# A change to a kernel

A Trainium2 kernel in Tile. Each change is traced through the code before it is run; then its result is given, and at the end why.

## The inputs

From the reference program:

~~~python
D_MODEL = 1024
BATCH = 1
SEQ = 1024
DEPTH = 2
N_MIXERS = 2
N_S5_LAYERS = (DEPTH + 1) // 2
N_ATTN_LAYERS = DEPTH // 2
N_META = 16
GRID_W = 64
HEAD_DIM = 64
N_Q_HEADS = D_MODEL // HEAD_DIM
N_KV_HEADS = N_Q_HEADS // 4
Q_PER_KV = N_Q_HEADS // N_KV_HEADS
QKV_WIDTH = (N_Q_HEADS + 2 * N_KV_HEADS) * HEAD_DIM
QUERY_BLOCK = 128
ROPE_THETA = 10000.0
ROPE_AXIS_DIM = HEAD_DIM // 2
QK_EPS = 1e-6
S5_GROUP_CH = 16
S5_GROUPS = D_MODEL // S5_GROUP_CH
S5_STATE = 64
S5_DT_MIN = 1e-3
S5_DT_MAX = 1e-1
D_FF = -(-8 * D_MODEL // (3 * 256)) * 256
LN_EPS = 1e-5
DEEPNORM_ALPHA = (2.0 * DEPTH) ** 0.25
DEEPNORM_BETA = (8.0 * DEPTH) ** -0.25
kernel_name = "hybrid_s5_gqa_deepnorm_encoder"
~~~

The reference program's inputs, by name, type and shape:

~~~text
x: float32 [1, 1024, 1024]
meta_tokens: float32 [16, 1024]
s5_lambda_re: float32 [1, 2, 64, 64]
s5_lambda_im: float32 [1, 2, 64, 64]
s5_log_dt: float32 [1, 2, 64]
s5_b_re: float32 [1, 2, 64, 64, 16]
s5_b_im: float32 [1, 2, 64, 64, 16]
s5_c_re: float32 [1, 2, 64, 16, 64]
s5_c_im: float32 [1, 2, 64, 16, 64]
s5_d: float32 [1, 1024]
s5_w_glu: float32 [1, 1024, 1024]
s5_w_out: float32 [1, 1024, 1024]
attn_w_qkv: float32 [1, 1024, 1536]
attn_q_gain: float32 [1, 64]
attn_k_gain: float32 [1, 64]
attn_w_out: float32 [1, 1024, 1024]
ffn_w_gate: float32 [2, 1024, 2816]
ffn_w_up: float32 [2, 1024, 2816]
ffn_w_down: float32 [2, 2816, 1024]
ln_gain: float32 [2, 2, 1024]
ln_bias: float32 [2, 2, 1024]
~~~

## The kernel

This version passes the check below. Parts that the changes do not touch are left out, as marked.

~~~python
import math
from contextlib import ExitStack
import concourse.bass as bass
import concourse.tile as tile
from concourse import mybir
from concourse._compat import with_exitstack
from concourse.masks import make_identity
FP32 = mybir.dt.float32
FP32R = mybir.dt.float32r
INT32 = mybir.dt.int32
ACTF = mybir.ActivationFunctionType
ALU = mybir.AluOpType
PSUM = bass.MemoryType.PSUM
L = 1040
D = 1024
# ... lines 16 to 25 stand in the diff
def bc(ap, dim, n):
    a = ap.unsqueeze(dim)
    shape = list(a.shape)
    shape[dim] = n
    return a.to_broadcast(shape)
class Pools:
    def __init__(self, tc):
        self.tc = tc
        self.open = {}
    def __call__(self, name, bufs=1, **kw):
        cm = self.tc.tile_pool(name=name, bufs=bufs, **kw)
        p = cm.__enter__()
        self.open[name] = cm
        return p
    def close(self, *names):
        for n in names:
            self.open.pop(n).__exit__(None, None, None)
    def close_all(self):
        for n in list(self.open)[::-1]:
            self.close(n)
def exp_parts(nc, pool, x, shape, name):
    V = nc.vector
    magic = 1.5 * 2.0 ** 23
    n = pool.tile(shape, FP32, name=name + "n")
    f = pool.tile(shape, FP32, name=name + "f")
    q = pool.tile(shape, FP32, name=name + "q")
    i2 = pool.tile(shape, INT32, name=name + "i")
    e = pool.tile(shape, FP32, name=name + "e")
    em = pool.tile(shape, FP32, name=name + "m")
    p2 = i2.bitcast(FP32)
    ts, stt = V.tensor_scalar, V.scalar_tensor_tensor
    M, AD, SU = ALU.mult, ALU.add, ALU.subtract
    ops = [
        lambda: ts(out=x, in0=x, scalar1=-87.0, scalar2=88.0, op0=ALU.max, op1=ALU.min),
        lambda: ts(out=n, in0=x, scalar1=1.0 / math.log(2.0), scalar2=magic, op0=M, op1=AD),
        lambda: ts(out=n, in0=n, scalar1=magic, scalar2=None, op0=SU),
        lambda: stt(out=f, in0=n, scalar=-0.693359375, in1=x, op0=M, op1=AD),
        lambda: stt(out=f, in0=n, scalar=2.12194440054690583e-4, in1=f, op0=M, op1=AD),
        lambda: ts(out=i2, in0=n, scalar1=127.0, scalar2=2.0 ** 23, op0=AD, op1=M),
        lambda: ts(out=q, in0=f, scalar1=1.0 / 5040.0, scalar2=None, op0=M),
    ]
    for c in (720.0, 120.0, 24.0, 6.0, 2.0, 1.0):
        ops.append(lambda c=c: stt(out=q, in0=q, scalar=1.0 / c, in1=f, op0=AD, op1=M))
    ops += [
        lambda: stt(out=e, in0=q, scalar=1.0, in1=p2, op0=AD, op1=M),
        lambda: V.tensor_tensor(out=q, in0=q, in1=p2, op=M),
        lambda: stt(out=em, in0=p2, scalar=1.0, in1=q, op0=SU, op1=AD),
    ]
    return (e, em), ops
def split_const(x, bits, n):
    out = []
    for _ in range(n - 1):
        m, e = math.frexp(x)
        c = math.ldexp(math.floor(m * 2 ** bits), e - bits)
        out.append(c)
        x -= c
    out.append(x)
    return out
def cmul(nc, out_r, out_i, ar, ai, br, bi, t1, t2, eng=None):
    V = eng or nc.vector
    V.tensor_tensor(out=t1, in0=ar, in1=br, op=ALU.mult)
    V.tensor_tensor(out=t2, in0=ai, in1=bi, op=ALU.mult)
    V.tensor_tensor(out=out_r, in0=t1, in1=t2, op=ALU.subtract)
    V.tensor_tensor(out=t1, in0=ar, in1=bi, op=ALU.mult)
    V.tensor_tensor(out=t2, in0=ai, in1=br, op=ALU.mult)
# ... lines 91 to 103 stand in the diff
    U = Uv(acc)
    tab = P("s5_tab")
    tab2 = P("s5_tab2")
    gp = P("s5_g", bufs=2)
    pw_p = P("s5_pw")
    xin = P("s5_xin", bufs=2)
    p1 = P("s5_in")
    xg_p = P("s5_xg")
    pc = P("s5_pc")
    ldt = pc.tile([64, 2], FP32, name="ldt")
    lre3 = pc.tile([64, 2, 64], FP32, name="lre")
    lim3 = pc.tile([64, 2, 64], FP32, name="lim")
    nc.sync.dma_start(out=lre3, in_=a["s5_lambda_re"][0].rearrange("d g p -> g d p"))
    nc.sync.dma_start(out=lim3, in_=a["s5_lambda_im"][0].rearrange("d g p -> g d p"))
    with nc.allow_non_contiguous_dma(reason="small"):
        nc.scalar.dma_start(out=ldt, in_=a["s5_log_dt"][0].rearrange("d g -> g d"))
    dsr = p1.tile([64, CH], FP32, name="dsr")
    def load_param(x):
        r = p1.tile([128, 2048], FP32, tag="raw", name="raw_" + x)
        for i, part in enumerate(("re", "im")):
            h, src = r[64 * i:64 * i + 64], a[f"s5_{x}_{part}"][0]
            if x == "b":
                nc.sync.dma_start(out=h.rearrange("g (d x) -> g d x", d=2), in_=src.rearrange("d g p c -> g d (p c)"))
            else:
                for d in range(2):
                    nc.sync.dma_start(out=h.rearrange("g (c d p) -> g c d p", c=CH, d=2)[:, :, d, :], in_=src[d])
        return r
    XK = {}
    def load_x(q):
        XK[q] = xin.tile([128, T, 256], FP32, tag="XK", name="XK")
        cs = slice(256 * q, 256 * q + 256)
        nc.sync.dma_start(out=XK[q][2:], in_=a["x"][0, 0:1008, cs].rearrange("(k t) d -> k t d", t=T))
        nc.sync.dma_start(out=XK[q][0:2], in_=a["meta_tokens"][:, cs].rearrange("(k t) d -> k t d", t=T))
    XT = xg_p.tile([128, T, CH], FP32, name="XT")
    load_x(0)
    raw_b = load_param("b")
    load_x(1)
    for k in range(2):
        nc.sync.dma_start(out=XT[64 * k:64 * k + 64],
                          in_=a["x"][0, 1008 + T * k:1008 + T * k + T, :].rearrange("t (g c) -> g t c", c=CH))
    def xg_copy(p, n):
        XG = xg_p.tile([128, 4 * n, T, CH], FP32, tag=f"XG{n}", name="XG", bufs=1 if n > 1 else 2)
        src = XK[p // 4][:, :, 64 * (p % 4):64 * (p % 4) + 64 * n]
        A.copy(out=XG, in_=src.rearrange("k t (g c) -> k g t c", c=CH))
        return XG
    def x_main(p, XG):
        b = bank()
        for j in range(4):
            transpose(b[:, 128 * j:128 * j + 128], XG[:, j].rearrange("k t c -> k (t c)"))
        A.copy(out=U[:, 4 * p:4 * p + 4, 0:128], in_=b.rearrange("p (g k) -> p g k", g=4))
    def x_tail():
        b = bank()
        transpose(b[:, :128], XT.rearrange("p t c -> p (t c)"))
        A.copy(out=U[:, :, 128:130], in_=b[:, :128].rearrange("p (k g) -> p g k", k=2))
    def param_T(x, raw):
        PT = tab.tile([128, 2, G, CH], FP32, name=x + "T")
        for h in range(4):
            b = bank()
            for c4 in range(4):
                c = 4 * h + c4
                transpose(b[:, c4 * 128:c4 * 128 + 128], raw[:, c::CH] if x == "b" else raw[:, c * 128:c * 128 + 128])
            A.copy(out=PT[:, :, :, 4 * h:4 * h + 4], in_=b.rearrange("p (c i g) -> p i g c", c=4, g=G))
        return PT[:, 0], PT[:, 1]
    load_x(2)
    raw_c = load_param("c")
    nc.sync.dma_start(out=dsr, in_=a["s5_d"][0].rearrange("(g c) -> g c", c=CH))
    load_x(3)
    A.preload_act_table_set("silu_and_others")
    shp = [64, 128]
    magic = 1.5 * 2.0 ** 23
    t = {n: pc.tile(shp, FP32, name=n) for n in
         ("xr", "th", "kk", "sn", "sh", "cm", "nr", "t1", "t2", "rden")}
    lre = lre3.rearrange("g d p -> g (d p)")
    lim = lim3.rearrange("g d p -> g (d p)")
    dt_, ops = exp_parts(nc, pc, ldt, [64, 2], "dt")
    for o in ops:
        o()
    for src, dst in ((lre3, t["xr"]), (lim3, t["th"])):
        V.tensor_tensor(out=dst.rearrange("g (d p) -> g d p", d=2), in0=src, in1=bc(dt_[0], 2, 64), op=ALU.mult)
    (mag, em), ops = exp_parts(nc, pc, t["xr"], shp, "mg")
    th, kk = t["th"], t["kk"]
    red = [
        lambda: V.tensor_scalar(out=kk, in0=th, scalar1=1.0 / (2.0 * math.pi), scalar2=magic, op0=ALU.mult, op1=ALU.add),
        lambda: V.tensor_scalar(out=kk, in0=kk, scalar1=magic, scalar2=None, op0=ALU.subtract),
    ]
    for c in split_const(2.0 * math.pi, 9, 4):
        red.append(lambda c=c: V.scalar_tensor_tensor(out=th, in0=kk, scalar=-c, in1=th, op0=ALU.mult, op1=ALU.add))
    red.append(lambda: V.tensor_scalar(out=th, in0=th, scalar1=-3.1415925, scalar2=3.1415925, op0=ALU.max, op1=ALU.min))
    red.append(lambda: A.activation(out=t["sh"], in_=th, func=ACTF.Sin, scale=0.5))
    red.append(lambda: A.activation(out=t["sn"], in_=th, func=ACTF.Sin))
    red.append(lambda: V.tensor_tensor(out=t["t1"], in0=lre, in1=lre, op=ALU.mult))
    red.append(lambda: V.tensor_tensor(out=t["t2"], in0=lim, in1=lim, op=ALU.mult))
    red.append(lambda: V.tensor_tensor(out=t["t1"], in0=t["t1"], in1=t["t2"], op=ALU.add))
    red.append(lambda: V.reciprocal(out=t["rden"], in_=t["t1"]))
    XG0 = xg_copy(0, 4)
    for i in range(max(len(red), len(ops))):
        for lst in (red, ops):
            if i < len(lst):
                lst[i]()
    for p in range(4):
        x_main(p, XG0[:, 4 * p:4 * p + 4])
    AC = pc.tile([64, 4, 128], FP32, name="AC")
    cm, nr, sh, sn, t1, t2, rden = (t[n] for n in ("cm", "nr", "sh", "sn", "t1", "t2", "rden"))
    V.scalar_tensor_tensor(out=cm, in0=sh, scalar=-2.0, in1=sh, op0=ALU.mult, op1=ALU.mult)
    V.tensor_tensor(out=AC[:, 1], in0=mag, in1=sn, op=ALU.mult)
    V.scalar_tensor_tensor(out=nr, in0=cm, scalar=1.0, in1=em, op0=ALU.add, op1=ALU.mult)
    V.tensor_tensor(out=nr, in0=nr, in1=cm, op=ALU.add)
    V.tensor_scalar(out=AC[:, 0], in0=nr, scalar1=1.0, scalar2=None, op0=ALU.add)
    u1 = pc.tile(shp, FP32, name="u1")
    u2 = pc.tile(shp, FP32, name="u2")
    V.tensor_tensor(out=t1, in0=nr, in1=lre, op=ALU.mult)
    V.tensor_tensor(out=t2, in0=AC[:, 1], in1=lim, op=ALU.mult)
    V.tensor_tensor(out=u1, in0=AC[:, 1], in1=lre, op=ALU.mult)
    V.tensor_tensor(out=u2, in0=nr, in1=lim, op=ALU.mult)
    V.tensor_tensor(out=t1, in0=t1, in1=t2, op=ALU.add)
    V.tensor_tensor(out=u1, in0=u1, in1=u2, op=ALU.subtract)
    V.tensor_tensor(out=AC[:, 2], in0=t1, in1=rden, op=ALU.mult)
    V.tensor_tensor(out=AC[:, 3], in0=u1, in1=rden, op=ALU.mult)
    acT = pw_p.tile([128, 4, G], FP32, name="acT")
    b = bank()
    for k in range(4):
        transpose(b[:, k * 64:k * 64 + 64], AC[:, k, :])
    Br, Bi = param_T("b", raw_b)
    x_tail()
    Hs = tab2.tile([128, G, CH], FP32, name="Hs")
    PO.tensor_tensor(out=Hs, in0=Br, in1=Bi, op=ALU.add)
    w1 = pw_p.tile([128, 512], FP32, name="w1")
    w2 = pw_p.tile([128, 512], FP32, name="w2")
    PW = pw_p.tile([128, 2, 9, G], FP32, name="PW")
    PO.memset(PW[:, 0, 0], 1.0)
    PO.memset(PW[:, 1, 0], 0.0)
    V.tensor_copy(out=PW[:, :, 1], in_=b[:, :128].rearrange("p (k g) -> p k g", k=2))
    A.copy(out=acT, in_=b[:, :256].rearrange("p (k g) -> p k g", k=4))
    P.close("s5_pc")
    XG1 = xg_copy(4, 4)
    for p in range(4):
        x_main(4 + p, XG1[:, 4 * p:4 * p + 4])
    for n in (1, 2, 4):
        s1 = w1[:, :n * G].rearrange("p (n g) -> p n g", g=G)
        s2 = w2[:, :n * G].rearrange("p (n g) -> p n g", g=G)
# ... lines 244 to 250 stand in the diff
        parts = [(rs, src[rs, 0, sl], src[rs, 1, sl]) for rs, sl in ((fw, sf), (bw, sb))]
        for rs, re, im in parts:
            eng.tensor_tensor(out=dst[1][rs], in0=re, in1=im, op=ALU.add)
            eng.tensor_tensor(out=dst[2][rs], in0=im if sign > 0 else re, in1=re if sign > 0 else im, op=ALU.subtract)
        yield
        for rs, re, im in parts:
            A.copy(out=dst[0][rs], in_=re)
    for _ in tables(V, G3, PW, slice(8, 0, -1), slice(1, 9), 1):
        pass
    Cr, Ci = param_T("c", raw_c)
    dsk = tab.tile([CH, G], FP32, name="dsk")
    b = bank()
    transpose(b[:CH, :G], dsr)
    A.copy(out=dsk, in_=b[:CH, :G])
    Cs = tab.tile([128, G, CH], FP32, name="Cs")
    xs_p = P("s5_xs", side="right")
    XS = xs_p.tile([128, NK, 2, G], FP32, name="XS")
    PO.memset(XS[:, 0], 0.0)
    NB = 4
    def g_batch(gb):
        gs = slice(NB * gb, NB * gb + NB)
# ... lines 272 to 279 stand in the diff
        V.tensor_tensor(out=k2, in0=k1, in1=k2, op=ALU.subtract)
        V.tensor_tensor(out=k3, in0=k1, in1=k3, op=ALU.add)
        W = gp.tile([128, NB, 2, 128], FP32, tag="W", name="W")
        for c2, src in enumerate((k2, k3)):
            b = bank()
            for j in range(NB):
                transpose(b[:, j * 128:(j + 1) * 128], src[:, j].rearrange("p s c -> p (s c)"))
            A.copy(out=W[:, :, c2, :], in_=b.rearrange("p (g m) -> p g m", g=NB))
        return W
    def x_batch(gb, W):
        for j0 in range(0, NB, 2):
            b = psx.tile([128, 2, 512], FP32, tag="bx", name="bx")
            g = NB * gb + j0
            for j in range(2):
                for c2 in range(2):
                    PE.matmul(b[0:64, j, c2 * NK:c2 * NK + NK - 1], W[:, j0 + j, c2, 0:64], U[:, g + j, 0:NK - 1],
# ... lines 296 to 311 stand in the diff
    def E(c2, g):
        return Eh[2 * g // G][:, c2, g % (G // 2)]
    def e_batch(gb):
        gs = slice(NB * gb, NB * gb + NB)
        g0 = NB * gb % (G // 2)
        q_r, q_s, q_d = (bc(q[:, :, gs].rearrange("p s g -> p g s"), 3, CH) for q in E3)
        c_r, c_i, c_s = (bc(c[:, gs], 2, T) for c in (Cr, Ci, Cs))
        er, ei = (Eh[2 * gb // NG][:, i, g0:g0 + NB] for i in range(2))
        PO.tensor_tensor(out=ek, in0=c_s, in1=q_r, op=ALU.mult)
        PO.tensor_tensor(out=er, in0=c_i, in1=q_s, op=ALU.mult)
        PO.tensor_tensor(out=er, in0=ek, in1=er, op=ALU.subtract)
# ... lines 323 to 341 stand in the diff
        W = Wn
    for q in range(4):
# ... lines 344 to 353 stand in the diff
    A.mul(SB[:, 1, 1], PW[:, 1, 8], -1.0)
    P.close("s5_pw", "s5_g", "s5_tab2")
    Eh[1] = P("s5_e1", side="right").tile([128, 2, G // 2, T, CH], FP32, name="E1")
    rp = P("s5_r")
    TA = rp.tile([128, 2, G], FP32, name="TA")
    TS = rp.tile([128, 2, G], FP32, name="TS")
    def inside(gb):
        gs = slice(NB * gb, NB * gb + NB)
        dI = rp.tile([CH, NB, CH], FP32, tag="dI", name="dI")
        PO.tensor_tensor(out=dI, in0=bc(ident[:CH, :CH], 1, NB), in1=bc(dsk[:, gs], 2, CH), op=ALU.mult)
        yield 2
        b = bank()
        for j in range(NB):
            g = NB * gb + j
            for c2, src in enumerate((Br, Bi)):
                for d in range(2):
                    r = slice(64 * d, 64 * d + 64)
                    PE.matmul(b[32 * d:32 * d + CH, j * 128:(j + 1) * 128], src[r, g],
                              E(c2, g)[r].rearrange("p s c -> p (s c)"), start=(c2 == 0), stop=(c2 == 1))
        yield 6
        Z = rp.tile([CH, NB, 2 * T - 1, CH], FP32, tag="Z", name="Z", bufs=2)
        bv = b[:64].rearrange("p (g s c) -> p g s c", g=NB, s=T)
        f0 = rp.tile([CH, NB, CH], FP32, tag="f0", name="f0")
        A.copy(out=f0, in_=bv[0:16, :, 0, :])
        A.copy(out=Z[:, :, 0:T, :], in_=bv[32:48])
        A.copy(out=Z[:, :, T:, :], in_=bv[0:16, :, 1:T, :])
        PO.tensor_tensor(out=dI, in0=dI, in1=f0, op=ALU.add)
        PO.tensor_tensor(out=Z[:, :, T - 1, :], in0=Z[:, :, T - 1, :], in1=dI, op=ALU.add)
        yield 8
        M0 = rp.tile([128, NB, 128], FP32, tag="M0", name="M0", bufs=2)
        Zf = Z.rearrange("p g s c -> p g (s c)")
        for t in range(T):
            o = (T - 1 - t) * CH
            nc.sync.dma_start(out=M0[CH * t:CH * t + CH], in_=Zf[:, :, o:o + 128])
        yield Y_AT
        banks = []
        for j0 in range(0, NB, 2):
            b = bank()
            for j in range(2):
                PE.matmul(b[:, j * NK:(j + 1) * NK], M0[:, j0 + j], U[:, NB * gb + j0 + j, :], start=True, stop=True)
            banks.append(b)
        yield Y_AT + 3
        for j0, b in zip(range(0, NB, 2), banks):
            g = NB * gb + j0
            A.copy(out=U[:, g:g + 2, :], in_=b[:, :2 * NK].rearrange("p (g k) -> p g k", g=2))
    def swap(lo, hi):
        n = hi - lo
        t = bank().rearrange("p (k c g) -> p k c g", c=2, g=G)[64:, :n]
        m0, m1 = NK - hi, NK - lo
        A.copy(out=t, in_=XS[64:, lo:hi])
        yield
        for cs, cp in [(slice(0, 2), A.copy)] if lo else [(slice(0, 1), A.copy), (slice(1, 2), V.tensor_copy)]:
            cp(out=XS[64:, lo:hi, cs], in_=XS[64:, m1 - 1:m0 - 1 if m0 else None:-1, cs])
            cp(out=XS[64:, m0:m1, cs], in_=t[:, ::-1, cs])
    work = {}
    cuts = [65, 61, 57, 53, 49, 45, 41, 37, 33, 29, 25, 21, 17, 13, 10, 7, 4, 0]
    sw = [(lo, hi) for hi, lo in zip(cuts, cuts[1:])]
    begun = []
    IN = {}
    def inputs(i):
        n = min(4, NK - i)
        t = psc.tile([128, 4, 2, G], FP32, tag="in", name="IN", bufs=2)
        A.copy(out=t[:, :n], in_=XS[:, i:i + n])
        for k in range(n):
            IN[i + k] = t[:, k]
# ... lines 419 to 427 stand in the diff
            if i >= work[gb][1]:
                at = next(work[gb][0], None)
# ... lines 430 to 436 stand in the diff
        V.tensor_tensor(out=TA, in0=SB[:, 0], in1=st, op=ALU.mult)
        V.tensor_tensor(out=TB, in0=SB[:, 1], in1=st, op=ALU.mult)
        V.tensor_tensor(out=TS, in0=TA, in1=bi, op=ALU.add)
        V.tensor_tensor(out=nx, in0=TS, in1=TB[:, ::-1], op=ALU.add)
        if sw and len(begun) < 2 and i > NK // 2:
            begun.append((sw[0][0], swap(*sw.pop(0))))
            next(begun[-1][1])
        while begun and NK - 1 - begun[0][0] <= i - 1:
            next(begun.pop(0)[1], None)
    for gb in list(work):
        for _ in work.pop(gb)[0]:
            pass
    P.close("s5_r", "s5_tab")
    split = late()
    y_p = P("s5_y", bufs=2)
    assert not sw and len(begun) == 1
    next(begun.pop()[1], None)
    ys = {}
    for ft in range(KT):
        for g0 in range(8 * ft, 8 * ft + 8, 2):
            b = bank()
            for j in range(2):
                g = g0 + j
                for c2 in range(2):
                    PE.matmul(b[:, j * NK:(j + 1) * NK], E(c2, g).rearrange("p s c -> p (s c)"), XS[:, :, c2, g],
                              start=(c2 == 0), stop=(c2 == 1))
            V.tensor_tensor(out=U[:, g0:g0 + 2, :], in0=U[:, g0:g0 + 2, :],
                            in1=b[:, :2 * NK].rearrange("p (g k) -> p g k", g=2), op=ALU.add)
        for _ in range({1: 2, 7: 1}.get(ft, 0)):
            split()
        if ft % 2:
            dst = ydram[(ft - 1) * 128:(ft + 1) * 128].rearrange("(g c) t k -> t c g k", c=CH)
            for t in range(T):
                eng = nc.gpsimd if t % 4 == 3 else nc.sync
                eng.dma_start(out=dst[t], in_=U[16 * t:16 * t + 16, 8 * ft - 8:8 * ft + 8, :])
            if ft < LATE_FT:
                for f in (ft - 1, ft):
# ... lines 474 to 480 stand in the diff
    return y
def gelu(nc, acc, y, ft):
    nc.scalar.activation(out=acc[:, ft, :].rearrange("p (k t) -> p t k", t=T), in_=y, func=ACTF.Gelu)
def Uv(acc):
    return acc.rearrange("p f (g k) -> p (f g) k", k=NK)
class Weights:
    def __init__(self, nc, n_units, n_raw):
        self.nc, self.nu, self.nr = nc, n_units, n_raw
        self.src = []
        self.centre = {}
        self.on_pool = set()
        self.raw = []
        self.unit = []
        self.free = []
        self.base = 0
        self.limit = 10 ** 6
    def add(self, src, shape):
        self.src.append((src, shape))
        self.free.append(False)
        return len(self.src) - 1
    def dma(self):
        while len(self.raw) < min(len(self.src), len(self.unit) + self.nr):
            src, shape = self.src[len(self.raw)]
            r = self.rp.tile([128, 1024], FP32, tag="raw", name="raw")
            if len(shape) == 2:
                r3 = r.rearrange("p (a b) -> p a b", a=shape[0])
                self.nc.sync.dma_start(out=r3, in_=src)
            else:
                self.nc.sync.dma_start(out=r, in_=src)
            self.raw.append(r)
    def split(self):
        n = len(self.unit)
        self.dma()
        r = self.raw[n]
        u = self.up[(n - self.base) % self.nu // (self.nu // 2)].tile([128, 2, 1024], FP32R, tag="unit", name="unit")
        A, V = self.nc.scalar, self.nc.vector
        c = self.centre.get(n, False)
        if c is None:
            m = self.rp.tile([128, 1], FP32, tag="mean", name="mean")
            A.activation(out=u[:, 1], in_=r, func=ACTF.Copy, scale=-1.0 / 1024, accum_out=m)
            c = m
        if c is False:
            A.copy(out=u[:, 0], in_=r)
            E = self.nc.gpsimd if n in self.on_pool else V
            E.tensor_tensor(out=u[:, 1], in0=r, in1=u[:, 0].bitcast(FP32), op=ALU.subtract)
        else:
            w = 1024 // c.shape[1]
            for i in range(c.shape[1]):
                x = slice(w * i, w * i + w)
                A.activation(out=u[:, 0, x], in_=r[:, x], func=ACTF.Identity, bias=c[:, i:i + 1])
                V.scalar_tensor_tensor(out=u[:, 1, x], in0=r[:, x], scalar=c[:, i:i + 1], in1=u[:, 0, x].bitcast(FP32),
                                       op0=ALU.add, op1=ALU.subtract)
        self.unit.append(u)
# ... lines 534 to 538 left out
    def get(self, n):
        while len(self.unit) <= n:
# ... lines 541 to 557 left out
class Net:
    def __init__(self, nc, tc, P, a):
        self.nc, self.tc, self.P, self.a = nc, tc, P, a
        self.bg = []
        self.ln_s = {}
    def group_done(self, work=HALF, tick=True):
        if tick:
            self.w.tick()
        for it in list(self.bg):
            it[1] -= work
            while it in self.bg and it[1] <= 0:
                self.bg_step(it)
    def bg_step(self, it):
        try:
            it[1] += next(it[0])
        except StopIteration:
            self.bg.remove(it)
    def start(self, gen, key):
        it = [gen, 0, key]
        self.bg.append(it)
        self.bg_step(it)
        return it
    def flush(self, key):
        for it in list(self.bg):
            while it[2] == key and it in self.bg:
                self.bg_step(it)
    def bank(self, name="bk"):
        return self.ps.tile([128, 512], FP32, tag="b", name=name)
# ... lines 586 to 594 left out
    def rstd(self, v, eps, n, pool):
        A, V = self.nc.scalar, self.nc.vector
        y = pool.tile([128, 348], FP32, tag="y", name="rs_y", bufs=2)[:, :n]
        u = pool.tile([128, 348], FP32, tag="u", name="rs_u", bufs=2)[:, :n]
        A.activation(out=y, in_=v, func=ACTF.Ln, bias=eps)
        A.activation(out=y, in_=y, func=ACTF.Exp, scale=-0.5)
        A.activation(out=u, in_=y, func=ACTF.Square)
        V.scalar_tensor_tensor(out=u, in0=v, scalar=eps, in1=u, op0=ALU.add, op1=ALU.mult)
        V.scalar_tensor_tensor(out=u, in0=u, scalar=3.0, in1=y, op0=ALU.subtract, op1=ALU.mult)
        return u
    def ln_square(self, t, o, on_dve=False):
# ... lines 606 to 612 left out
        if o > 1:
            (nc.vector if on_dve else nc.gpsimd).tensor_tensor(out=part, in0=part, in1=sq, op=ALU.add)
    def layer_norm(self, tok, ln, last=False, save=None):
        nc = self.nc
        V, A, PE, PO = nc.vector, nc.scalar, nc.tensor, nc.gpsimd
# ... lines 618 to 622 left out
        yield (3,3,3)[tok] if ln == 1 else 3.0
        v = self.bank()[:, :n]
# ... lines 625 to 630 left out
        def finish(k):
            if not last:
                V.scalar_tensor_tensor(out=self.Hl[:, k, t0:t0 + n], in0=x[k], scalar=bias(k),
                                       in1=self.Hh[:, k, t0:t0 + n].bitcast(FP32), op0=ALU.add, op1=ALU.subtract)
        for k in range(KT):
# ... lines 636 to 640 left out
            if k % 2:
                yield 1.8
        finish(KT - 2)
        finish(KT - 1)
        def residual():
            yield (20.,20.,20.)[tok] if ln == 1 else 28.0
            sz = tp.tile([128, 348], FP32, tag="s", name="lnz", bufs=2)[:, :n]
            for k in range(1, KT):
                PO.tensor_tensor(out=sz, in0=x[0] if k == 1 else sz, in1=x[k], op=ALU.add)
                yield 0.9
            yield 4.0
            mz = self.bank()[:, :n]
            PE.matmul(mz, self.ones, sz, start=True, stop=True)
            for k in range(KT):
                b = self.bias_c[:, 8 * ln + k:8 * ln + k + 1]
                V.scalar_tensor_tensor(out=x[k], in0=x[k], scalar=b, in1=mz, op0=ALU.add, op1=ALU.subtract)
                yield 0.9
# ... lines 658 to 662 left out
    def split(self, k, t0, n):
        x = self.acc[:, k, t0:t0 + n]
        h = self.Hh[:, k, t0:t0 + n]
        self.nc.scalar.copy(out=h, in_=x)
# ... lines 667 to 670 left out
    def terms(self, units, j, tok):
        t0, n = TOK[tok]
        out = []
        for k in range(KT):
            u = self.w.get(units[k // 4])
            c = (k % 4) * 256 + j * 128
            out.append((u[:, 0, c:c + 128], u[:, 1, c:c + 128], self.Hh[:, k, t0:t0 + n], self.Hl[:, k, t0:t0 + n]))
        return out
    def add_square(self, wt, c0):
        v = wt.rearrange("(k p) n -> p k n", p=128)
        return [self.w.add(v[:, 4 * h:4 * h + 4, c0:c0 + 256], (4, 256)) for h in range(2)]
    def linear(self, pairs, evac, after=None, tail=1, phases=None):
        np_ = len(pairs)
        seq = []
        if phases:
            banks = {}
            for n, (prepare, ks) in enumerate(phases):
                prepare(ks)
                for t in range(3):
                    for j in range(2):
                        if n == 0:
                            banks[j, t] = self.bank()[:, :TOK[t][1]]
# ... lines 693 to 704 left out
        for i, j, t, end in seq:
            b = self.bank()[:, :TOK[t][1]]
# ... lines 707 to 713 left out
    def ffn(self, i, units, ln, last=False, save=None):
        nc = self.nc
        V, A = nc.vector, nc.scalar
        n_ch = NF // 2
        def gate_up(c, gt, f, t):
            ug, uu, _ = units[c]
# ... lines 720 to 722 left out
            bg = self.bank()[:, :n]
            self.prod(bg, self.terms(ug, f, t))
            self.group_done()
            bu = self.bank()[:, :n]
# ... lines 727 to 731 left out
            A.copy(out=gh, in_=sg)
            V.tensor_tensor(out=gt[:, 1, f, t0:t0 + n], in0=sg, in1=gh.bitcast(FP32), op=ALU.subtract)
            self.group_done()
        def down(c, gt, t):
# ... lines 736 to 739 left out
            for o in range(KT):
                b = self.bank()[:, :n]
                tm = []
                for f in range(2):
                    u = self.w.get(ud[f])
                    tm.append((u[:, 0, o * 128:(o + 1) * 128], u[:, 1, o * 128:(o + 1) * 128],
# ... lines 746 to 748 left out
                if c == 0:
                    V.scalar_tensor_tensor(out=x, in0=x, scalar=ALPHA, in1=b, op0=ALU.mult, op1=ALU.add)
                else:
                    V.tensor_tensor(out=x, in0=x, in1=b, op=ALU.add)
# ... lines 753 to 772 left out
    def rope(self, b, t, dst, gcol, rmat, wait=3.0):
        nc = self.nc
        V, A, PE = nc.vector, nc.scalar, nc.tensor
# ... lines 776 to 779 left out
        A.copy(out=raw, in_=b)
        A.activation(out=sq, in_=b, func=ACTF.Square)
        yield wait
        ms = self.bank()[:, :n]
        PE.matmul(ms, self.blk, sq, start=True, stop=True)
        ro = self.bank()[:, :n]
        PE.matmul(ro, rmat, raw, start=True, stop=True)
        u = self.rstd(ms, self.eps_qk, n, tp)
        V.scalar_tensor_tensor(out=raw, in0=raw, scalar=gcol, in1=self.cos[:, t0:t0 + n], op0=ALU.mult, op1=ALU.mult)
        V.tensor_tensor(out=sq, in0=self.sin[:, t0:t0 + n], in1=ro, op=ALU.mult)
        V.tensor_tensor(out=raw, in0=raw, in1=sq, op=ALU.add)
        V.scalar_tensor_tensor(out=dst, in0=raw, scalar=-0.5, in1=u, op0=ALU.mult, op1=ALU.mult)
    def attention(self, rest_v, free):
        nc, P = self.nc, self.P
        V, A, PE, PO = nc.vector, nc.scalar, nc.tensor, nc.gpsimd
        acc, lp = self.acc, self.ln_p
        kps = [P("a_k0", side="right")]
        qp = P("a_q", bufs=3, side="right")
# ... lines 798 to 802 left out
        def rows(par):
            return slice(64 * par, 64 * par + 64)
        def mask_rows(KB):
            PO.memset(KB[64:66, :L].bitcast(FP32), 0.0)
            PO.memset(KB[64:66, L:].bitcast(FP32), MASK)
        def k_stack(j):
# ... lines 809 to 813 left out
            for t0, n in TOK:
                ts = slice(t0, t0 + n)
                A.copy(out=KA[rows(par), ts], in_=k[:, ts])
                yield
                V.tensor_tensor(out=KA[rows(1 - par), ts], in0=k[:, ts], in1=KA[rows(par), ts].bitcast(FP32), op=ALU.subtract)
                yield
            A.copy(out=KA[:, L:], in_=KA[:, :TP - L].bitcast(FP32))
            nc.sync.dma_start(out=KB[:64].bitcast(FP32), in_=KA[rows(par)].bitcast(FP32))
            yield
        def v_stack(j):
            v = self.vf[:, :, 64 * j:64 * j + 64]
            VA = VAs[j] = vp.tile([128, KBS, 128], FP32R, tag="VA", name="VA")
            for n, ks in ((KB_N, slice(0, 4)), (KB_N, slice(4, KBS - 1)), (nkey(KBS - 1), slice(KBS - 1, KBS))):
                A.copy(out=VA[:n, ks, :64], in_=v[:n, ks])
                yield
                PO.tensor_tensor(out=VA[:n, ks, 64:], in0=v[:n, ks], in1=VA[:n, ks, :64].bitcast(FP32), op=ALU.subtract)
                yield
        def q_pair(h):
# ... lines 832 to 834 left out
            for t0, n in TOK:
                ts = slice(t0, t0 + n)
                A.copy(out=QH[:, ts], in_=q[:, ts])
                yield
                PO.tensor_tensor(out=QL[:, ts], in0=q[:, ts], in1=QH[:, ts].bitcast(FP32), op=ALU.subtract)
                yield
            pairs[h // 2] = (QH, QL)
        def q_stack(h):
# ... lines 843 to 845 left out
            PO.memset(QB[64:66].bitcast(FP32), 1.0)
# ... lines 847 to 851 left out
        def first():
# ... lines 853 to 858 left out
            PO.memset(QB[64:66].bitcast(FP32), 1.0)
            A.copy(out=KA[rows(0), :L], in_=k)
            V.tensor_copy(out=QA[rows(0)], in_=q)
            V.tensor_copy(out=QA[rows(1)], in_=q)
            A.copy(out=KB[:64, :L], in_=k)
            V.tensor_tensor(out=KA[rows(1), :L], in0=k, in1=KA[rows(0), :L].bitcast(FP32), op=ALU.subtract)
            V.tensor_tensor(out=QB[:64], in0=q, in1=QA[rows(0)].bitcast(FP32), op=ALU.subtract)
            A.copy(out=KA[:, L:], in_=KA[:, :TP - L].bitcast(FP32))
            A.copy(out=KB[:64, L:], in_=KB[:64, :TP - L].bitcast(FP32))
            qs[0] = (QA, QB)
        def rem_stack(j):
            RA = sp.tile([128, 128], FP32R, tag="RA", name="RA", bufs=1)
            RB = sp.tile([66, 128], FP32R, tag="RB", name="RB", bufs=1)
            PO.memset(RA[:, 64:].bitcast(FP32), 0.0)
            PO.memset(RB[:64, 64:].bitcast(FP32), 0.0)
            PO.memset(RB[64:66].bitcast(FP32), 1.0)
            va, vb = (x[:, :64].rearrange("p (a b n) -> p a b n", a=2, b=2) for x in (RA, RB))
            for hp in range(2):
                q = acc[rows(hp), 2 * j:2 * j + 2, 256 * NP:]
                for r in range(2):
                    A.copy(out=va[rows(r), :, hp], in_=q)
# ... lines 880 to 896 left out
        def scores(k):
# ... lines 898 to 900 left out
            for t in range(3):
                ks = slice(348 * t, 348 * t + 348)
# ... lines 903 to 907 left out
            k.P = k.u.P[k.i] = pp.tile([128, TP], FP32, tag="P", name="P", bufs=4)
            A.activation(out=k.P.rearrange("p (t n) -> p t n", t=3), in_=k.S[:, :, :348], func=ACTF.Exp, bias=k.mx, accum_out=k.l)
        def norm(k):
            V.reciprocal(out=k.l, in_=k.l)
            PO.tensor_scalar(out=k.P, in0=k.P, scalar1=k.l, scalar2=1.0, op0=ALU.mult, op1=ALU.mult)
        def kts(s):
            return range(2 * s, min(2 * s + 2, KBS))
        def turn(u, s):
# ... lines 916 to 923 left out
        def high(u, s):
            m, w, n, full = part(u, s)
            u.ph[s] = pp.tile([128, n], FP32R, tag=f"ph{n}", name="ph", bufs=full)
            A.copy(out=u.ph[s][:m, :w], in_=u.t[s][:m, :w])
# ... lines 928 to 940 left out
        def out_lo(u):
            u.tmp = lp.tile([128, 348], FP32, tag="sq", name="tmp", bufs=4)[:64, :u.w]
            A.copy(out=u.tmp, in_=u.o[64:, :u.w])
        def out(u):
            tmp = u.tmp
            if u.p < NP:
                x = acc[rows(u.h % 2), u.h // 2, 256 * u.p:256 * u.p + 256]
                V.tensor_tensor(out=x, in0=u.o[:64, :u.w], in1=tmp, op=ALU.add)
                return
            o, t4 = (x.rearrange("p (a b n) -> p a b n", a=2, b=2) for x in (u.o[:64, :u.w], tmp))
            for hp in range(2):
                x = acc[rows(hp), 2 * u.j:2 * u.j + 2, 256 * NP:]
                V.tensor_tensor(out=x, in0=o[:, :, hp], in1=t4[:, :, hp], op=ALU.add)
        def run(gen):
            for _ in gen:
                pass
# ... lines 957 to 960 left out
        P.close("ps")
        kps.append(P("a_k1"))
# ... lines 963 to 965 left out
        ps_s = P("ps_s", bufs=2, space=PSUM)
        ps_t = P("ps_t", bufs=2, space=PSUM)
# ... lines 968 to 982 left out
        def piece():
            while extra:
                try:
                    next(extra[0])
# ... lines 987 to 990 left out
        for n, u in enumerate(units):
# ... lines 992 to 996 left out
            turn(u, 0)
# ... lines 998 to 1000 left out
            turn(u, 1)
# ... lines 1002 to 1011 left out
            turn(u, 2)
# ... lines 1013 to 1023 left out
            turn(u, 3)
            low(u, 2)
            turn(u, 4)
# ... lines 1027 to 1040 left out
            if p == 1 and h % 4 < 2 and u.j + 1 < 4:
                extra.append((k_stack, v_stack)[h % 4](u.j + 1))
            if p == 2 and h + 2 < NH:
                if h % 2 == 0:
                    while extra and (h + 2) // 2 not in pairs:
# ... lines 1046 to 1052 left out
        P.close("ps_t", "ps_s", "a_p", "a_s", "a_v", "a_k1", "a_q", "a_k0")
        self.ps = P("ps", bufs=8, space=PSUM)
def whole(nc, tc, a, out):
    P = Pools(tc)
    N = Net(nc, tc, P, a)
    V, A, PE, PO = nc.vector, nc.scalar, nc.tensor, nc.gpsimd
    dr = P("dram", space=bass.MemoryType.DRAM)
    xdram = dr.tile([D, T, NK], FP32, name="xdram")
    xres = dr.tile([D, L], FP32, name="xres")
    hres = dr.tile([D, L], FP32, name="hres")
    ydram = dr.tile([D, T, NK], FP32, name="ydram")
# ... lines 1064 to 1068 left out
    PO.memset(N.ones, 1.0 / D)
    N.eps_ln = con.tile([128, 1], FP32, name="eps_ln")
    PO.memset(N.eps_ln, LN_EPS)
    N.eps_qk = con.tile([128, 1], FP32, name="eps_qk")
    PO.memset(N.eps_qk, QK_EPS)
# ... lines 1074 to 1079 left out
    def ffn_units(i):
        r = []
        for c in range(NF // 2):
            ug = N.add_square(a["ffn_w_gate"][i], 256 * c)
            uu = N.add_square(a["ffn_w_up"][i], 256 * c)
            ud = [w.add(a["ffn_w_down"][i][(2 * c + f) * 128:(2 * c + f + 1) * 128, :], (1024,)) for f in range(2)]
            w.centre.update({n: None for n in ud})
            r.append((ug, uu, ud))
# ... lines 1088 to 1106 left out
    PO.memset(N.blk, 0.0)
    for i in range(2):
        PO.memset(N.blk[64 * i:64 * i + 64, 64 * i:64 * i + 64], 1.0 / 64)
    N.ps = P("ps", bufs=8, space=PSUM)
# ... lines 1111 to 1115 left out
    w.up.append(P("w_unit1", bufs=NU // 2))
    N.ln_p = P("ln", bufs=2, side="right")
    def open_small():
        N.tmp = P("tmp", bufs=3, side="right")
    open_small()
    yst = P("yst", bufs=2, side="right")
    rowp = P("rows", bufs=2, side="right")
# ... lines 1123 to 1135 left out
    def small():
        smr = rowp.tile([68, 128], FP32, name="smr", bufs=1)
        rpm = rowp.tile([128, 128], FP32, name="rpm", bufs=1)
        yield 12.0
# ... lines 1140 to 1145 left out
        yield 3.0
        b = N.bank()
        PE.transpose(b[:, :66], smr[:66], ident[:66, :66])
        V.tensor_copy(out=N.small, in_=b[:, :66])
        yield 3.0
        PE.matmul(b[:, 128:160], N.ones, N.small[:, 32:64], start=True, stop=True)
        bm = rowp.tile([128, 4], FP32, name="bm", bufs=1)
        V.tensor_reduce(out=bm, in_=b[:, 128:160].rearrange("p (l k) -> p l k", k=KT), axis=mybir.AxisListType.X, op=ALU.add)
        V.tensor_tensor(out=N.bias_c.rearrange("p (l k) -> p l k", k=KT),
                        in0=N.small[:, 32:64].rearrange("p (l k) -> p l k", k=KT), in1=bc(bm, 2, KT), op=ALU.subtract)
        V.tensor_scalar(out=N.small[:, :32], in0=N.small[:, :32], scalar1=-0.5, scalar2=None, op0=ALU.mult)
        V.tensor_scalar(out=N.small[:, 64:65], in0=N.small[:, 64:65], scalar1=0.125, scalar2=None, op0=ALU.mult)
        V.tensor_scalar(out=rq, in0=rpm, scalar1=N.small[:, 64:65], scalar2=None, op0=ALU.mult)
        V.tensor_scalar(out=rk, in0=rpm, scalar1=N.small[:, 65:66], scalar2=None, op0=ALU.mult)
    def centre_x():
        yield 6.0
        sx = yst.tile([128, T, NK], FP32, tag="sx", name="sx", bufs=1)
        ys = [load_y(nc.sync, yst, xdram, k) for k in range(2)]
        for k in range(KT):
            yield 3.5
            if k:
                PO.tensor_tensor(out=sx, in0=ys[0] if k == 1 else sx, in1=ys[k], op=ALU.add)
                ys.append(load_y(nc.sync, yst, xdram, (k + 1) % KT))
        ys.append(load_y(nc.sync, yst, xdram, 1))
        yield 8.0
        sf = sx.rearrange("p t k -> p (t k)")
        for t0, n in TOK:
            b = N.bank()[:, :n]
            PE.matmul(b, N.ones, sf[:, t0:t0 + n], start=True, stop=True)
            A.copy(out=sf[:, t0:t0 + n], in_=b)
        for k in range(KT):
            yield 2.6
            xn = yst.tile([128, T, NK], FP32, tag="xn", name="xn", bufs=1).rearrange("p t k -> p (t k)")
            PO.tensor_tensor(out=xn.rearrange("p (k t) -> p t k", t=T), in0=ys[KT + k], in1=sx, op=ALU.subtract)
            nc.gpsimd.dma_start(out=xres[128 * k:128 * k + 128], in_=xn)
            if k + 2 < KT:
                ys.append(load_y(nc.sync, yst, xdram, k + 2))
# ... lines 1183 to 1185 left out
        A.activation(out=sg, in_=b, func=ACTF.Sigmoid)
        x = acc[:, o, t0:t0 + n]
        V.tensor_tensor(out=x, in0=x, in1=sg, op=ALU.mult)
# ... lines 1189 to 1196 left out
    def res_evac(o, t, b):
        t0, n = TOK[t]
        x = acc[:, o, t0:t0 + n]
        V.scalar_tensor_tensor(out=x, in0=x, scalar=ALPHA, in1=b, op0=ALU.mult, op1=ALU.add)
# ... lines 1201 to 1205 left out
    def row_means(wt, units, pool, name, wait, pace):
# ... lines 1207 to 1210 left out
        def gen():
            yield wait
            rows = []
            for k in range(KT + 1):
                if k < KT:
                    rows.append(pool.tile([128, 1024], FP32, tag="rows", name="rows"))
# ... lines 1217 to 1220 left out
                yield pace
# ... lines 1222 to 1225 left out
    N.linear(glu, glu_evac, after=resplit(xres), phases=[(glu_phase, (k, k + 1)) for k in range(0, KT, 2)])
    for key in ("small", "centre", "sout"):
        N.flush(key)
    P.close("rows", "yst")
    N.linear(sout, res_evac, after=lambda t: N.start(N.layer_norm(t, 0), ("ln", t)), tail=2)
    N.gt_p = P("gt", side="right")
    rowp = P("rows", bufs=2, side="right")
# ... lines 1233 to 1235 left out
    P.close("rows")
    P.close("gt")
    P.close("tmp")
    kvp = P("kv", side="right")
    kfp = P("kf", side="right")
    N.kf = kfp.tile([128, 2, L], FP32, name="kf")
    N.vf = kvp.tile([128, KBS, 256], FP32, name="vf")
    tabp = P("ropetab", side="right")
# ... lines 1244 to 1257 left out
    def values(kt, us):
        n = KB_N if kt < KBS - 1 else L - KB_N * (KBS - 1)
        b = N.bank()
        tm = []
        ks = slice(KB_N * kt, KB_N * kt + n)
        for k in range(KT):
            u = w.get(us[k // 4])
            c = (k % 4) * 256
            tm.append((N.Hh[:, k, ks], N.Hl[:, k, ks], u[:, 0, c:c + 256], u[:, 1, c:c + 256]))
        N.prod(b[:n, :256], tm)
        A.copy(out=N.vf[:n, kt, :], in_=b[:n, :256])
    A.preload_act_table_set("natural_log_exp_and_others")
    for t in range(3):
        flush_ln(t)
        for j in range(2):
            b = N.bank()[:, :TOK[t][1]]
# ... lines 1274 to 1282 left out
    P.close("w_unit1")
# ... lines 1284 to 1290 left out
    def free():
# ... lines 1292 to 1294 left out
        P.close("H")
    N.attention(rest, free)
    w.limit = len(w.src)
    P.close("ropetab", "kf", "kv")
    w.up.append(P("w_unit1", bufs=NU // 2))
# ... lines 1300 to 1303 left out
    N.linear(aout, res_evac, after=lambda t: N.start(N.layer_norm(t, 2), ("ln", t)), tail=2)
    N.gt_p = P("gt", side="right")
    N.ffn(1, f1, 3, last=True)
    outp = P("outp", bufs=3, side="right")
    for t in range(3):
# ... lines 1309 to 1311 left out
        while c0 < t0 + n:
            m = min(128, t0 + n - c0)
            ot = outp.tile([128, D], FP32, tag="ot", name="ot")
            for h in range(2):
                b = N.bank()
                for f in range(4):
                    PE.transpose(b[:m, f * 128:(f + 1) * 128], acc[:, 4 * h + f, c0:c0 + m], ident)
                if h:
                    A.copy(out=ot[:m, 512:], in_=b[:m])
# ... lines 1321 to 1345 left out
def kernel(**inputs):
    import numpy as _np
    import concourse.bacc as _bacc
    from concourse.bass_utils import run_bass_kernel_spmd as _run
# ... lines 1350 to 1362 left out
~~~

## The check

Each version is built for the chip and then run in the instruction-level simulator with its race detector on. The run must end, and the outputs must be finite and agree with the reference within bounds. A version can fail by a data race, a semaphore race, a deadlock, NaN or inf, wrong values, a read of memory that it has not written, or a refusal by the build. The simulator fills memory that was never written with NaN and refuses most reads of bytes that still belong to an earlier tile. Tile gives a tile its slot at its first write; tiles of one tag take their slots in the order in which the code first writes them, while other ready work may be reordered; a deadlock over slots is found when the kernel is built.

## Change 1, to the kernel above

~~~diff
--- before.py
+++ after.py
@@ -16,10 +16,9 @@
 KT = 8
 G = 64
 LATE_FT = 4
-EARLY = 4
 Y_AT = 18
 X_AT, E_AT = 2, 10
-E_PACE, L_PACE = 7.9, 6.2
+E_PACE, L_PACE, L_AT = 6.0, 6.2, 10
 CH = 16
 T = 8
 NK = L // T
@@ -91,13 +90,10 @@
     V.tensor_tensor(out=out_i, in0=t1, in1=t2, op=ALU.add)
 def s5_phase(nc, tc, P, a, ident, acc, xres, ydram, late):
     V, A, PE, PO = nc.vector, nc.scalar, nc.tensor, nc.gpsimd
-    ps = [P("s5_ps", bufs=3, space=PSUM)]
-    psx = P("s5_psx", space=PSUM)
-    pst = P("s5_pst", space=PSUM)
-    turn = [0]
+    ps = P("s5_ps", bufs=4, space=PSUM)
+    psx = P("s5_psx", bufs=2, space=PSUM)
     def bank(name="b"):
-        turn[0] += 1
-        return ps[turn[0] % 5 // 3 if len(ps) > 1 else 0].tile([128, 512], FP32, tag="b", name=name)
+        return ps.tile([128, 512], FP32, tag="b", name=name)
     def transpose(out, x):
         n = x.shape[0]
         PE.transpose(out, x, ident[:n, :n])
@@ -244,7 +240,7 @@
         cmul(nc, PW[:, 0, n + 1:2 * n + 1], PW[:, 1, n + 1:2 * n + 1],
              PW[:, 0, 1:n + 1], PW[:, 1, 1:n + 1],
              bc(PW[:, 0, n], 1, n), bc(PW[:, 1, n], 1, n), s1, s2)
-    G3 = [tab2.tile([128, T, G], FP32, name="G0")] + [pst.tile([128, T, G], FP32, name=f"G{i}") for i in (1, 2)]
+    G3 = [tab2.tile([128, T, G], FP32, name=f"G{i}") for i in range(3)]
     E3 = [tab.tile([128, T, G], FP32, name=f"E{i}") for i in range(3)]
     fw, bw = slice(0, 64), slice(64, 128)
     def tables(eng, dst, src, sf, sb, sign):
@@ -272,8 +268,7 @@
         shp = [128, NB, T, CH]
         q_r, q_s, q_d = (bc(q[:, :, gs].rearrange("p s g -> p g s"), 3, CH) for q in G3)
         h_r, h_i, h_s = (bc(h[:, gs], 2, T) for h in (Br, Bi, Hs))
-        k1 = pst.tile(shp, FP32, tag="k1", name="k1")
-        k2, k3 = (gp.tile(shp, FP32, tag=f"k{i}", name=f"k{i}") for i in (2, 3))
+        k1, k2, k3 = (gp.tile(shp, FP32, tag=f"k{i}", name=f"k{i}") for i in range(3))
         V.tensor_tensor(out=k1, in0=h_s, in1=q_r, op=ALU.mult)
         V.tensor_tensor(out=k2, in0=h_i, in1=q_s, op=ALU.mult)
         V.tensor_tensor(out=k3, in0=h_r, in1=q_d, op=ALU.mult)
@@ -296,16 +291,16 @@
                               start=True, stop=True)
                     PE.matmul(b[64:128, j, c2 * NK:c2 * NK + NK - 1], W[:, j0 + j, c2, 64:128], U[:, g + j, NK - 1:0:-1],
                               start=True, stop=True)
-            for c2 in range(2):
-                A.copy(out=XS[:, 1:NK, c2, g:g + 2],
-                       in_=b[:, :, c2 * NK:c2 * NK + NK - 1].rearrange("p g k -> p k g"))
+            A.copy(out=XS[:, 1:NK, :, g:g + 2],
+                   in_=b[:, :, :2 * NK].rearrange("p g (c k) -> p k c g", c=2)[:, :NK - 1])
     PC = pw_p.tile([128, 2, T, G], FP32, name="PC")
     s1 = w1.rearrange("p (n g) -> p n g", g=G)
     s2 = w2.rearrange("p (n g) -> p n g", g=G)
     def out_side():
-        PO.tensor_tensor(out=Cs, in0=Cr, in1=Ci, op=ALU.add)
-        cmul(nc, PC[:, 0], PC[:, 1], PW[:, 0, 0:8], PW[:, 1, 0:8], bc(acT[:, 2], 1, T), bc(acT[:, 3], 1, T), s1, s2, eng=PO)
-        yield from tables(PO, E3, PC, slice(0, 8), slice(7, None, -1), -1)
+        cmul(nc, PC[:, 0], PC[:, 1], PW[:, 0, 0:8], PW[:, 1, 0:8], bc(acT[:, 2], 1, T), bc(acT[:, 3], 1, T), s1, s2)
+        for _ in tables(V, E3, PC, slice(0, 8), slice(7, None, -1), -1):
+            pass
+        V.tensor_tensor(out=Cs, in0=Cr, in1=Ci, op=ALU.add)
     NG = G // NB
     ek = tab.tile([128, NB, T, CH], FP32, name="ek")
     Eh = {}
@@ -323,19 +318,18 @@
         PO.tensor_tensor(out=ei, in0=c_r, in1=q_d, op=ALU.mult)
         PO.tensor_tensor(out=ei, in0=ei, in1=ek, op=ALU.subtract)
     W = g_batch(0)
-    side = out_side()
     for gb in range(NG):
         p = 8 + gb - X_AT
         if 8 <= p < NG:
             x_main(p, nxg)
-        if gb in (1, 6):
-            next(side, None)
         if gb == E_AT:
             P.close("s5_xg", "s5_in", "s5_xin")
             Eh[0] = P("s5_e0", side="right").tile([128, 2, G // 2, T, CH], FP32, name="E0")
-            for b in range(EARLY):
-                e_batch(b)
-        Wn = g_batch(gb + 1) if gb + 1 < NG else None
+        if gb + 1 < NG:
+            Wn = g_batch(gb + 1)
+        else:
+            Wn = None
+            out_side()
         if 7 <= p < NG - 1:
             nxg = xg_copy(p + 1, 1)
         x_batch(gb, W)
@@ -344,10 +338,9 @@
         dst = xres[q * 256:q * 256 + 256].rearrange("(g c) t k -> t c g k", c=CH)
         for t in range(T):
             nc.sync.dma_start(out=dst[t], in_=U[16 * t:16 * t + 16, 16 * q:16 * q + 16, :])
-    P.close("s5_pst", "s5_psx")
-    ps.append(P("s5_ps2", bufs=2, space=PSUM))
+    P.close("s5_psx")
     psc = P("s5_psc", space=PSUM)
-    SBT = psc.tile([128, 3, 2, G], FP32, name="SB")
+    SBT = psc.tile([128, 4, 2, G], FP32, name="SB")
     SB, TB = SBT[:, :2], SBT[:, 2]
     A.copy(out=SB[:, 0], in_=bc(PW[:, 0, 8], 1, 2))
     A.copy(out=SB[:, 1, 0], in_=PW[:, 1, 8])
@@ -419,9 +412,9 @@
     inputs(2)
     for i in range(2, NK):
         for gb in range(NG):
-            if i == 2 + int(E_PACE * (gb - EARLY)):
+            if i == 2 + int(E_PACE * gb):
                 e_batch(gb)
-            l0 = 3 + int(L_PACE * gb)
+            l0 = L_AT + int(L_PACE * gb)
             if i == l0:
                 work[gb] = [inside(gb), l0]
         for gb in list(work):
@@ -430,7 +423,7 @@
                 if at is None:
                     del work[gb]
                 else:
-                    work[gb][1] = 3 + int(L_PACE * gb) + at
+                    work[gb][1] = L_AT + int(L_PACE * gb) + at
         if i % 4 == 2 and i + 4 < NK:
             inputs(i + 4)
         st, nx, bi = XS[:, i - 1], XS[:, i], IN.pop(i)
@@ -474,7 +467,7 @@
                     ys[f] = load_y(nc.scalar, y_p, ydram, f)
                 for f in (ft - 1, ft):
                     gelu(nc, acc, ys[f], f)
-    P.close("s5_e1", "s5_e0", "s5_xs", "s5_psc", "s5_ps2", "s5_ps", "s5_y")
+    P.close("s5_e1", "s5_e0", "s5_xs", "s5_psc", "s5_ps", "s5_y")
 def load_y(eng, pool, src, ft, tag="y"):
     y = pool.tile([128, T, NK], FP32, tag=tag, name="y", bufs=2 if tag == "y" else 1)
     eng.dma_start(out=y, in_=src[ft * 128:(ft + 1) * 128])
~~~

### Trace

1. The hunks in order.
- Constants: `EARLY` goes, `E_PACE` is 6.0, and `L_AT` = 10 is new.
- PSUM pools: `s5_ps` has 4 bufs and `s5_psx` 2. `s5_pst` and the alternating `turn` go.
- `G3`: all three tiles are in `s5_tab2` (SBUF).
- `g_batch`: k1, k2, k3 are in `gp` under tags k0, k1, k2.
- `x_batch`: one `A.copy` for both c2 values.
- `out_side`: a plain function on Vector, called at gb = 15. `Cs` comes last.
- Main loop: no early `e_batch`.
- After the loop: only `s5_psx` closes, there is no `s5_ps2`, and `SBT` is [128,4,2,G].
- Scan loop: `e_batch(gb)` at 2+int(6.0·gb), `inside` from 10+int(6.2·gb), and its restart offset likewise.
- Final close: no `s5_ps2`.

2. PSUM space. `[128, 512]` FP32 is one bank, so `ps` takes 4. `bx` [128,2,512] is two banks, and with 2 bufs that is 4. The sum is 8 of 8. After `P.close("s5_psx")`, `SBT` is 4·2·64·4 = 2048 B, one bank, and `IN` has two more: 4+1+2 = 7. `SB` is planes 0 and 1, and `TB` is plane 2. Plane 3 is never read in the printed lines. The old total was 3+2+3 = 8, so any other PSUM pool open then would already have been refused.

3. Names. Do `EARLY`, `pst`, `turn` or `side` survive anywhere? The printed users are all in removed lines. `ps.tile` in `bank` now acts on a pool, not a list, and the removed `ps.append` was the only other list use. The names close cleanly.

4. `x_batch` copy. `b[:, :, :2 * NK]` is [128,2,260]. Split as (c k) and permuted it is [128,130,2,2], cut to [128,129,2,2]. The output `XS[:, 1:NK, :, g:g+2]` is [128,129,2,2]. That is partition plus three free dims, within a 4-D operand. Matmuls fill columns 0..128 and 130..258 of each bank. Columns 129 and 259 are unwritten, and the cut at k < 129 leaves both out. Every matmul is a lone `start=True` group, so clearing another's bits loses nothing. The copy reads after the matmuls of both banks, a dependency that Tile orders.

5. `G3` and k tiles. Vector writes G1 and G2 with `tables`, and each `parts` entry uses one partition range for both inputs. The two SBUF inputs therefore start in the same quadrant. In `g_batch` all operands start at partition 0. PE transposes read k2 and k3, which stay in SBUF. Tags k0..k2 are distinct, with two bufs each. No reader needs k1 after `V.tensor_tensor(out=k3, in0=k1, in1=k3, ...)`.

6. `out_side`. At gb = 15 it reads `PW`, `acT` and w1/w2 viewed as [128,8,64] (512 elements, exact), and writes `PC`. These live in `s5_pw`, closed only after `A.mul(SB[:, 1, 1], ...)`. `for _ in tables(...)` runs past the single yield, so `dst[0]` (E0) is written too. `Cs` is written before the first `e_batch`, now at i = 2. Every table has its writer first.

7. Are all 16 E batches made, each before use? gb = 0: i = 2. gb = 8: i = 50. gb = 15: i = 92, below 130. `inside` reads E at its second step, l0+2: gb 0 at 12, gb 8 at 10+49+2 = 61, gb 15 at 10+93+2 = 105. Each read follows its write. `Eh[0]` is opened at gb = 10 and `Eh[1]` before the scan, so the key for gb ≥ 8 exists at i = 50. The last stage of gb 15 is 103+21 = 124, before 130, and a drain loop follows anyway.

8. Can four `b` slots deadlock? `inside` holds one bank from l0+2 to l0+6, and two from l0+18 to l0+21. With gb+3, l0 shifts by 18 or 19, so its single bank opens at l0+20 or l0+21 while the pair is still live: three. `swap` begins at i = 66 and 67 and finishes at i ≥ 130−lo: 69, 73, 77. Two are usually live. Program-order demand therefore reaches five with four slots.

9. Does that close a cycle? A blocked newcomer waits for a holder. A swap holder needs only Activation and Vector copies plus scan steps, and those steps use `psc` tiles, not `b`. The pair's evacuation needs only its own matmul and `U`. A single holder needs a `Z` slot, released by `M0` DMAs of gb−2, which need the M0 readers of gb−4. Those readers were issued at about l0−7, before that M0 write at about l0−4. No holder waits on a later `b` tile. Other ready work may pass a blocked write, so the excess costs time rather than causing deadlock. Step 8 does not become a fault.

10. SBUF total while `s5_xin`, `s5_in` and `s5_xg` are open with `XS`, in bytes. acc 33280. tab 8192·2+256+4096+6144+2048 = 28928. tab2 4096+6144 = 10240. g 8192+12288 = 20480. pw 1024+4096+4608+4096 = 13824. xin 16384. in 8256. xg 512+8192+4096 = 12800. XS 66560. Sum 210752.

11. By the Trainium skill's SBUF page about 208 KiB is usable. That leaves about 2,100 B for constants. Printed users suggest ident, ones and blk (512 each), small 288, bias_c 128 and eps 64: 2016 B, which fits. `rq` and `rk` would add 1024 B if they share that pool, and then it would exceed by about 950 B. Their declarations are left out, so the total cannot be settled.

12. The scan peak after the close: E0 and E1 65536, XS 66560, tab 28928, acc 33280, rp 1024+256+7680+256+4096 = 13312. That is 207616 and unchanged, so constants are at most about 5,200 B. This does not decide step 11.

13. Ordering of the reused regions: `s5_e0` takes space freed by `s5_xg`. The last `x_main` is p = 15 at gb = 9, before the close at gb = 10. The first E0 write is now later than before, which only loosens it. The DMAs of `U` to `xres` precede the `inside` evacuations in code and are tracked.

14. Weighing. Indices, tables, E timing and PSUM space all close. The riskiest new access is the merged `A.copy` out of `bx`, closed by `[:, :NK - 1]`. Two doubts remain. The tight SBUF sum, with unseen constants, would be a build refusal. The five-against-four bank demand has no cycle in the printed lines. A pass is the likelier forecast, with space as the main alternative.

Verdict before the run: it passes the check (chance of passing: 69 in 100).

### Result

The version deadlocked.

~~~text
DeadlockException: Deadlock detected!
Tile b_1928 (needed by I-1929, InstTensorCopy from kernel.py::396) is waiting for a slot of tag 'b' (without tag= or offset=, a tile's tag is its name) of pool 's5_ps' (bufs=4); all of that tag's slots are held by b_1871, b_1874, b_1896, b_1907.
If the tiles on a line above must be live at the same time, raise bufs= for their tag or give some of them another tag.
  line 1351, in kernel: with tile.TileContext(nc) as tc:
~~~

## Trying a fix

The waiting `InstTensorCopy` fits `A.copy(out=t, in_=XS[64:, lo:hi])` in `swap`. Step 8's count of five holds. At i = 65 gb 6 takes b_1871 and b_1874, evacuated at 68. At 66 the first swap takes b_1896, last read at 69. At 67 gb 9's single bank is b_1907, read at 71, and the second swap asks for b_1928. All four holders are freed only by Activation copies coded after I-1929, itself an Activation copy. The change set this off by dropping `ps.append(P("s5_ps2", bufs=2, space=PSUM))`: 3+2 slots became 4. A repair must supply a fifth. Singles never overlap (l0+2 to l0+6, the next from l0+8), so one separate bank serves them. Separate banks for the two swaps would need nine.

~~~diff
--- before.py
+++ after.py
@@ -340,4 +340,5 @@
             nc.sync.dma_start(out=dst[t], in_=U[16 * t:16 * t + 16, 16 * q:16 * q + 16, :])
     P.close("s5_psx")
+    ps2 = P("s5_ps2", space=PSUM)
     psc = P("s5_psc", space=PSUM)
     SBT = psc.tile([128, 4, 2, G], FP32, name="SB")
@@ -356,5 +357,5 @@
         PO.tensor_tensor(out=dI, in0=bc(ident[:CH, :CH], 1, NB), in1=bc(dsk[:, gs], 2, CH), op=ALU.mult)
         yield 2
-        b = bank()
+        b = ps2.tile([128, 512], FP32, tag="b", name="b")
         for j in range(NB):
             g = NB * gb + j
@@ -468,5 +469,5 @@
                 for f in (ft - 1, ft):
                     gelu(nc, acc, ys[f], f)
-    P.close("s5_e1", "s5_e0", "s5_xs", "s5_psc", "s5_ps", "s5_y")
+    P.close("s5_e1", "s5_e0", "s5_xs", "s5_psc", "s5_ps2", "s5_ps", "s5_y")
 def load_y(eng, pool, src, ft, tag="y"):
     y = pool.tile([128, T, NK], FP32, tag=tag, name="y", bufs=2 if tag == "y" else 1)
~~~

In code order `s5_ps` then holds at most one pair and two swaps, four of four, and `s5_ps2` one single of one. Successive pairs do not overlap: 18 to 21 after l0, the next from 24. PSUM is 4+1+3 = 8 banks, with nothing spare. The pool opens after `s5_psx` closes and shuts before `s5_ps`. What remains is a fault hidden behind the deadlock, such as a race; a pass is likelier. Chance of passing: 83 in 100.

The patched version passed the check.

The pass confirms that a fifth slot ends the deadlock; the patched version was not run on a chip. "A repair must supply a fifth" is too strict: a repair may also lower the demand, for instance by keeping only one swap live at a time. This is a cure with no added order: swaps and banks overlap as before. It gives up the single `b` pool and the last spare PSUM bank. "Separate banks for the two swaps would need nine" holds only with `s5_ps` at bufs=4; with 3 the sum would be 3+2+3 = 8.

## Why change 1 failed

Where an engine issues its instructions in the order in which the code writes them, live tiles of one tag, counted in code order, must fit its bufs when the extra tile's first write is on that engine and each release is coded on that engine after it. The rule comes from the message and the code; the message names no blocking edge. Before the change, 3+2 slots stood behind `bank()`, filled in rotation through `turn[0] % 5 // 3`.

On a chip. The build stops while the instructions are being ordered, so no program exists and nothing reaches a chip.

The trace in hindsight. Step 8 reached the right count: "Program-order demand therefore reaches five with four slots." One detail in it is wrong. Where the single bank of gb+3 opens at l0+21, the pair of gb is evacuated first in code order, so the two overlap only in the l0+20 case, which is the case of gb 6 and gb 9. Step 9 went wrong. It assumed that "Other ready work may pass a blocked write, so the excess costs time rather than causing deadlock." It looked for a holder that needs a later `b` tile. It did not place each holder's last reader in code order against the fifth tile's first write, and step 14 carried the error into the forecast. That scheduling may reorder ready work is no promise that it will free a slot.

Step 2 compared bank totals only. It missed that the removed `s5_ps2` cut the slots behind `bank()` during the scan from five to four.

The space doubt of step 11 is not a fault shown here. The patched version keeps those SBUF allocations and passed.

To carry over. When a change merges or shrinks the pools behind a shared tile tag, list every holder at the busiest loop step. If demand exceeds bufs and each release stands later in the code than the extra tile's first write, on the same engine and with that engine's order fixed as written, forecast a slot deadlock instead of relying on reordering.
